# A change to a kernel

A Trainium2 kernel in Tile for eight cores. Each change is traced through the code before it is run; then its result is given, and at the end why.

## The inputs

From the reference program:

~~~python
D_MODEL = 1024
BATCH = 1
SEQ = 256
DEPTH = 2
GRID_W = 64
CTX_LEN = 256
ROPE_BASE = 10000.0
ROPE_DIM = 64
ROPE_FREQS = ROPE_DIM // 4
NORM_EPS = 1e-6
MASK_VALUE = -1e30
DIFF_HEADS = 4
DIFF_DIM = 64
DIFF_VDIM = 2 * DIFF_DIM
DIFF_QBLOCK = 128
HGRN_HEADS = 4
HGRN_DK = 128
HGRN_DV = 128
HGRN_CHUNK = 64
SWA_Q_HEADS = 8
SWA_KV_HEADS = 2
SWA_GROUP = SWA_Q_HEADS // SWA_KV_HEADS
SWA_DIM = 64
WINDOW = 128
SWA_BLOCK = 128
BRANCH_WIDTH = 512
N_BRANCHES = 3
D_FF = 4 * D_MODEL
SPLIT_SIZES = (DIFF_HEADS * 2 * DIFF_DIM, DIFF_HEADS * 2 * DIFF_DIM, DIFF_HEADS * DIFF_VDIM,
               HGRN_HEADS * HGRN_DK, HGRN_HEADS * HGRN_DK, HGRN_HEADS * HGRN_DK,
               HGRN_HEADS * HGRN_DV, HGRN_HEADS * HGRN_DV,
               SWA_Q_HEADS * SWA_DIM, SWA_KV_HEADS * SWA_DIM, SWA_KV_HEADS * SWA_DIM,
               N_BRANCHES * D_MODEL)
IN_WIDTH = sum(SPLIT_SIZES)
F32 = jnp.float32
kernel_name = "hybrid_diffattn_hgrn2_swa_dit"
def setup_float32(seed: int = 0) -> dict:
    key = jax.random.key(0)
    ks = jax.random.split(key, 17)
    def nrm(k, shape, scale):
        return jax.random.normal(k, shape, F32) * scale
    return {
        "x": nrm(ks[0], (BATCH, SEQ, D_MODEL), 1.0),
        "c": nrm(ks[1], (BATCH, D_MODEL), 1.0),
        "ctx": nrm(ks[2], (BATCH, CTX_LEN, D_MODEL), 1.0),
        "c_ctx": nrm(ks[3], (D_MODEL,), 1.0),
        "w_ada": nrm(ks[4], (DEPTH, D_MODEL, 6 * D_MODEL), 0.5 * D_MODEL ** -0.5),
        "b_ada": nrm(ks[5], (DEPTH, 6 * D_MODEL), 0.01),
        "norm_g": 1.0 + nrm(ks[6], (DEPTH, 4, D_MODEL), 0.02),
        "w_in": nrm(ks[7], (DEPTH, D_MODEL, IN_WIDTH), D_MODEL ** -0.5),
        "diff_lambda": nrm(ks[8], (DEPTH, 4, DIFF_DIM), 0.1),
        "diff_subln": 1.0 + nrm(ks[9], (DEPTH, DIFF_VDIM), 0.02),
        "hgrn_lb": nrm(ks[10], (DEPTH, 2, HGRN_HEADS * HGRN_DK), 0.1),
        "hgrn_norm": 1.0 + nrm(ks[11], (DEPTH, HGRN_DV), 0.02),
        "swa_sink": nrm(ks[12], (DEPTH, SWA_Q_HEADS), 0.5),
        "w_branch": nrm(ks[13], (DEPTH, N_BRANCHES, BRANCH_WIDTH, D_MODEL), BRANCH_WIDTH ** -0.5),
        "w_out": nrm(ks[14], (DEPTH, D_MODEL, D_MODEL), D_MODEL ** -0.5),
        "w_mlp_up": nrm(ks[15], (DEPTH, D_MODEL, D_FF), D_MODEL ** -0.5),
        "w_mlp_down": nrm(ks[16], (DEPTH, D_FF, D_MODEL), D_FF ** -0.5),
    }
def setup_float32(seed=0):
    import zlib
    import numpy as np
    out = dict(_drawn_inputs(seed))
    spreads = {}
    factors = {'norm_g': 3.203,
     'diff_lambda': 4.901,
     'diff_subln': 8.0,
     'hgrn_lb': 8.0,
     'hgrn_norm': 8.0,
     'swa_sink': 8.0}
    for name, (base, spread) in spreads.items():
        noise = np.random.default_rng([zlib.crc32(name.encode()), seed]).standard_normal(out[name].shape)
        drawn = base * np.exp(spread * noise) if base else spread * noise
        out[name] = __import__('jax').numpy.asarray(drawn.astype(out[name].dtype))
    for name, factor in factors.items():
        out[name] = (out[name] * factor).astype(out[name].dtype)
    return out
def setup_inputs():
    return {k: jnp.asarray(v).astype(jnp.bfloat16) for k, v in setup_float32(0).items()}
~~~

## The kernel

This version passes the check below. Parts that the changes do not touch are left out, as marked.

~~~python
import math
import numpy as np
import ml_dtypes
import concourse.bass as bass
import concourse.tile as tile
from concourse import mybir
BF = mybir.dt.bfloat16
F32 = mybir.dt.float32
F16 = mybir.dt.float16
U16 = mybir.dt.uint16
ACT = mybir.ActivationFunctionType
OP = mybir.AluOpType
# ... lines 13 to 17 left out
def _consts():
# ... lines 19 to 39 left out
    for m in (64, 32, 16, 8, 4):
# ... lines 41 to 45 left out
        masks.append((same & ~up_s & up_t).astype(np.float32))
# ... lines 47 to 50 left out
    mats.append(w)
    masks.append((same & (s <= t)).astype(np.float32))
# ... lines 53 to 62 left out
    for b_ in range(2):
        ind[idx, b_, 2 * (idx % 16) + b_] = 1.0
# ... lines 65 to 73 stand in the diff
    dr = pid % 2
    kvh = pid // 4
    pool = tc.alloc_tile_pool(name="main", bufs=1) if False else None
    with tc.sbuf_pool(name="w", bufs=1) as wp, tc.sbuf_pool(name="a", bufs=1) as ap, \
            tc.sbuf_pool(name="wk", bufs=2) as kp, tc.sbuf_pool(name="wq", bufs=4) as qp, tc.psum_pool(name="ps", bufs=8) as pp, \
            tc.manual_schedule(engines={mybir.EngineType.PE, mybir.EngineType.Activation, mybir.EngineType.DVE, mybir.EngineType.SP}):
        def ps(dt=F32):
            return pp.tile([128, 512], F32, name="ps", tag="b") if dt == F32 else pp.tile([128, 1024], BF, name="psb", tag="b")
        def bc(a, axis, n):
            a = a.unsqueeze(axis)
            shp = list(a.shape)
            shp[axis] = n
            return a.to_broadcast(shp)
        def dma(out, in_, gate=None):
            r = nc.sync.dma_start(out=out, in_=in_)
            if gate is not None:
                tc.add_manual_dep(r.ins, gate.ins.name, mybir.DependencyInfo(mybir.DependencyClass.Sync, mybir.DependencyReason.DATA), reason="prefetch window")
# ... lines 91 to 144 left out
        T.transpose(out=t1[:, 0:16], in_=prc[:], identity=ident[0:16, 0:16])
# ... lines 146 to 148 left out
        V.tensor_scalar(out=cc_[:], in0=t1[:, 0:16], scalar1=-80.0, scalar2=None, op0=OP.max)
        S.activation(out=ce[:], in_=cc_[:], func=ACT.Exp, scale=-1.0)
        V.tensor_scalar(out=ce[:], in0=ce[:], scalar1=1.0, scalar2=None, op0=OP.add)
        V.reciprocal(out=ct[:], in_=ce[:])
        cact = wp.tile([128, 8, 2], BF, name="cact")
        V.tensor_tensor(out=cact[:], in0=ct[:].rearrange("p (s k) -> p k s", s=2), in1=t1[:, 0:16].rearrange("p (s k) -> p k s", s=2), op=OP.mult)
        def ada_cols(ws):
            t = ps()
            for j, w in enumerate(ws):
                for k in range(8):
                    T.matmul(t[:, 2 * j:2 * j + 2], lhsT=w(k), rhs=cact[:, k, :], start=k == 0, stop=k == 7)
# ... lines 160 to 163 left out
        def exchange(pairs, **pat):
            with tc.collective(replica_groups=GROUPS, shared_outs=[o for o, _ in pairs], sems=len(pairs)) as cc:
                for (o, i), sem in zip(pairs, cc.sems):
# ... lines 167 to 172 stand in the diff
            exchange(pairs, rearrange=pat)
        def mod_tables(raw, l, ch, n, name):
# ... lines 175 to 177 left out
            last["mod"] = V.tensor_tensor(out=sh[:], in0=raw[:, 0:8, :], in1=bc(bT[:, o:o + 8], 2, 2), op=OP.add)
# ... lines 179 to 182 left out
        mods = {}
        last = {}
# ... lines 185 to 190 left out
        h0 = [ap.tile([128, 8, 256], BF, name=f"h0{q}", tag=f"hTa{q}") for q in range(2)]
# ... lines 192 to 238 left out
        T.transpose(out=t1[:, 0:96], in_=pr1[:], identity=ident[0:96, 0:96])
        T.transpose(out=t1[:, 128:192], in_=pr2[0:64, :], identity=ident[0:64, 0:64])
        V.tensor_copy(out=bT[:], in_=t1[:, 0:96])
        V.tensor_copy(out=gT[:, 0:64], in_=t1[:, 128:192])
        in_rstd(1)
        in_diag(1)
        mods[0, 0] = mod_tables(mAg[:].rearrange("p r (c s) -> p (r c) s", s=2), 0, 0, 0, "00")
# ... lines 246 to 254 left out
        def load_mlp(l, gate=None):
# ... lines 256 to 273 left out
        sink = wp.tile([128, 2], BF, name="sink")
# ... lines 275 to 286 left out
        for h in range(2):
            for q, nm in enumerate(("ctx", "x")):
                dma(out=xs[q * 64 + h * 32:q * 64 + h * 32 + 32, :], in_=ins[nm][0, bass.ds(pid * 32, 32), h * 512:(h + 1) * 512])
# ... lines 290 to 293 left out
        merge_w = {0: load_merge(0)}
        merge_w[0][2]((2,))
        mlp_w = {}
        sinkf = wp.tile([128, 2], F32, name="sinkf")
        lamp = ap.tile([128, 2, 2, 64], F32, name="lamp", tag="gr")
        lams = wp.tile([128, 4], F32, name="lams")
        lame = wp.tile([128, 4], F32, name="lame")
        sgn = wp.tile([128, 2], F32, name="sgn")
        lbd = wp.tile([128, 128], F32, name="lbd")
        lb1 = wp.tile([128, 128], F32, name="lb1")
        olb1 = wp.tile([128, 128], F32, name="olb1")
# ... lines 305 to 310 stand in the diff
            S.activation(out=lame[:], in_=lams[:], func=ACT.Exp)
            yield
            for l in range(2):
                li = 0.8 - 0.6 * math.exp(-0.3 * l)
# ... lines 315 to 320 stand in the diff
            V.tensor_scalar(out=lbd[:], in0=lbd[:], scalar1=-80.0, scalar2=None, op0=OP.max)
            S.activation(out=lbd[:], in_=lbd[:], func=ACT.Exp, scale=-1.0)
# ... lines 323 to 328 stand in the diff
            V.tensor_copy(out=gT[:, 64:68], in_=t[:, 64:68])
            for l in range(2):
# ... lines 331 to 336 stand in the diff
            R = ROWS[sg]
            st = kp.tile([128, 4], F32, name=f"st{sg[-1]}")
            sq = ap.tile([128, 512], BF, name=f"sq{sg[0]}")
            S.activation(out=sq[R], in_=xr[R], func=ACT.Square, accum_out=st[R, 3:4])
            return st
        def residual(sg, y, g2, st, norm=True):
# ... lines 343 to 348 left out
            S.activation(out=sq, in_=y, func=ACT.Square, accum_out=st[R, 0:1])
# ... lines 350 to 352 left out
            T.matmul(t[:, 0:1], lhsT=pair(R), rhs=st[R, 0:1], start=True, stop=True)
# ... lines 354 to 372 left out
            def update():
                V.scalar_tensor_tensor(out=x, in0=w, scalar=r[:, 0:1], in1=x, op0=OP.mult, op1=OP.add)
# ... lines 375 to 394 left out
            def add(q, e):
                last["h"] = V.tensor_tensor(out=mine[q][:, 2 * e:2 * e + 2], in0=tmp[q][:, 2 * e:2 * e + 2], in1=pj(sh, e, q), op=OP.add)
# ... lines 397 to 410 left out
            last["ada"] = V.tensor_copy(out=m1[:], in_=ada_cols(tiles_of(wad1, 4) + tiles_of(wad2, 2))[:, 0:12])
# ... lines 412 to 420 left out
        def mod_rest(l, n):
# ... lines 422 to 425 left out
            gq = kp.tile([128, 8, ns], F32, name="gq_")
# ... lines 427 to 432 left out
            for kk in range(4):
                for si, q in enumerate(sg):
                    for h in range(2):
                        r0 = q * 64 + h * 32
                        T.matmul(t[r0:r0 + 32, kk * 128:kk * 128 + 128], lhsT=gb[:, h * 4 + kk, si, :], rhs=ident, start=True, stop=True)
# ... lines 438 to 441 left out
        def mod_cols(l, n):
            key = (l, 0 if n == 0 else 1)
            ch = 0 if n == 0 else 3
            o = (ch - 2 * (1 - l)) * 8
# ... lines 446 to 452 stand in the diff
        def mixer(l, hs, post):
            full = l == 0
            i0 = 0 if full else 2
            wT, wN = win[l]
            NQ = 4 - i0
            qs = (0, 1) if full else (1,)
            parts = [(0, 1)] if full else [(1,), (0,)]
            nq = NQ * 128
            Y = ap.tile([128, NQ, 384], BF, name="Y")
            Yrt = ap.tile([32 * len(qs), 8, 384], BF, name="Yrt", tag="Yr")
# ... lines 463 to 469 left out
            qh = ap.tile([128, 512], BF, name="qh")
            rawk = ap.tile([128, 512], BF, name="rawk")
            rawq = ap.tile([128, 512], BF, name="rawq")
            gs = ap.tile([128, 8, 3, NQ * 16], BF, name="gs", tag="gs")
            gr = ap.tile([128, 8, 3, NQ * 16], BF, name="gr", tag="gr")
            St = ap.tile([128, 4, 128], BF, name="St")
            qd = ap.tile([128, 512], BF, name="qd")
            kd = ap.tile([128, 512], BF, name="kd")
            zf = zc[:].rearrange("p i f -> p (i f)")
# ... lines 479 to 488 stand in the diff
                    o = (q - sg[0]) * 256
                    for k in range(8):
                        T.matmul(t[:, o:o + 256], lhsT=w[:, KC[k], c0:c0 + width], rhs=hs[q][:, k, :], start=k == 0, stop=k == 7)
                return t
            def z_proj(q):
                t = ps()
                for kk in range(8):
                    for i in range(2):
                        T.matmul(t[:, i * 128:(i + 1) * 128], lhsT=hs[q][:, kk, i * 128:i * 128 + 128], rhs=wN[:, KC[kk], 0:128], start=kk == 0 and i == 0, stop=kk == 7 and i == 1)
                return t
            def z_chain(sg):
                tz = {q: z_proj(q) for q in sg}
                for q in sg:
                    sl = half(q)
                    V.tensor_scalar(out=zf[:, sl], in0=tz[q][:, 0:256], scalar1=-20.0, scalar2=None, op0=OP.max)
                    S.activation(out=u[:, sl], in_=zf[:, sl], func=ACT.Exp, scale=-1.0)
                yield
                for q in sg:
                    sl = half(q)
                    S.activation(out=L1[:, sl], in_=u[:, sl], func=ACT.Ln, bias=1.0)
                    if full:
                        V.tensor_tensor(out=zf[:, sl], in0=zf[:, sl], in1=L1[:, sl], op=OP.add)
                        V.tensor_copy(out=nf[:, sl], in_=L1[:, sl])
                    else:
                        V.tensor_tensor(out=v3(u[:, sl]), in0=v3(u[:, sl]), in1=bc(lb1[:], 1, 2), op=OP.mult)
                        V.tensor_tensor(out=zf[:, sl], in0=zf[:, sl], in1=L1[:, sl], op=OP.add)
                yield
                for q in sg:
                    sl = half(q)
                    if full:
                        S.activation(out=kn[:, sl], in_=zf[:, sl], func=ACT.Exp, scale=-1.0)
                    else:
                        kr = ap.tile([128, 512], F32, name="kr")
                        S.activation(out=u[:, sl], in_=u[:, sl], func=ACT.Ln, bias=1.0)
# ... lines 523 to 529 stand in the diff
                o = sg[0] * 256
                n = len(sg) * 256
# ... lines 532 to 538 stand in the diff
                V.tensor_scalar(out=c_[:, 0:n], in0=t[:, 0:n], scalar1=-80.0, scalar2=None, op0=OP.max)
# ... lines 540 to 542 left out
            def hq_proj():
                t = projT(256, qs)
                tq = ap.tile([128, 512], F32, name="tq", tag="kr")
                if full:
                    S.activation(out=tq[:, 0:nq], in_=t[:, 0:nq], func=ACT.Tanh, scale=0.5)
                    V.scalar_tensor_tensor(out=qh[:, 0:nq], in0=tq[:, 0:nq], scalar=1.0, in1=t[:, 0:nq], op0=OP.add, op1=OP.mult)
                else:
                    c_ = sigmoid(t, nq, "q")
# ... lines 551 to 557 stand in the diff
                n = len(sg) * 256
                o = sg[0] * 256 if key == "k" or full else 0
                S.activation(out=raw[:, o:o + n], in_=t[:, 0:n], func=ACT.Copy, scale=scale)
                yield
                if 1 in sg:
                    lo = o + n - 256
                    t2 = ps()
                    T.matmul(t2[:, 0:256], lhsT=swapm, rhs=raw[:, lo:lo + 256], start=True, stop=True)
                    rs = kp.tile([128, 256], BF, name="rs")
                    rc = kp.tile([128, 256], BF, name="rc")
                    V.tensor_tensor(out=rc[:], in0=raw[:, lo:lo + 256], in1=cosT, op=OP.mult)
# ... lines 569 to 575 stand in the diff
                    t = ps()
                    i_ = [2 * q + e for q in sg for e in range(2)]
                    for kk in range(8):
                        for n_, i in enumerate(i_):
                            T.matmul(t[:, n_ * w:(n_ + 1) * w], lhsT=hs[i // 2][:, kk, (i % 2) * 128:(i % 2) * 128 + 128], rhs=wN[:, KC[kk], c0:c0 + w], start=kk == 0 and n_ == 0, stop=kk == 7 and i == i_[-1])
                        if kk == 3:
# ... lines 582 to 588 stand in the diff
                for n_ in range(NQ):
                    i = i0 + n_
                    for k in range(8):
                        T.matmul(t[:, n_ * 64:(n_ + 1) * 64], lhsT=hs[i // 2][:, k, i % 2::2], rhs=wN[:, KC[k], 448:512], start=k == 0, stop=k == 7)
                gt_ = ap.tile([128, 256], F32, name="gt_")
                m = nq // 2
                yo = Y[:, :, 320:384]
                f3 = lambda a: a.rearrange("p (i f) -> p i f", f=64)
                if full:
                    S.activation(out=gt_[:, 0:m], in_=t[:, 0:m], func=ACT.Tanh, scale=0.5)
                    V.scalar_tensor_tensor(out=yo, in0=f3(gt_[:, 0:m]), scalar=1.0, in1=f3(t[:, 0:m]), op0=OP.add, op1=OP.mult)
                else:
                    c_ = sigmoid(t, m, "g")
# ... lines 602 to 608 stand in the diff
                for q in qs:
                    o = (q - qs[0]) * 256
                    for k in range(8):
                        T.matmul(t[:, o:o + 256], lhsT=wT[:, KC[k], 384 + 128 * j:512 + 128 * j], rhs=hs[q][:, k, :], start=k == 0, stop=k == 7)
                    if q == 0:
                        yield
                go = gs[:, :, j, :].rearrange("p s (i t) -> p i s t", t=32)
                v4 = lambda a: a.rearrange("p (i s t) -> p i s t", s=8, t=32)
                if full:
                    last["proj"] = S.activation(out=go, in_=v4(t[:, 0:nq]), func=ACT.Tanh, scale=0.5)
                else:
                    c_ = sigmoid(t, nq, "m")
                    yield
                    last["proj"] = S.activation(out=go, in_=v4(c_[:, 0:nq]), func=ACT.Exp, scale=-1.0)
                yield
            def m_send():
# ... lines 625 to 633 stand in the diff
                for n_ in range(NQ):
                    i = i0 + n_
                    T.matmul(t[:, n_ * 128:(n_ + 1) * 128], lhsT=nf[:, i * 128:(i + 1) * 128], rhs=cd[:, w, :], start=True, stop=True)
                return t
            def states():
                yield from need(("z", 0), ("z", 1), ("hv", 0), ("hv", 1))
                t = ps()
                T.matmul(t[:], lhsT=cd[:, 1, :], rhs=nf[:], start=True, stop=True)
                tt_ = ps()
                for i in range(4):
                    T.matmul(tt_[:, i:i + 1], lhsT=nf[:, i * 128:(i + 1) * 128], rhs=ones16[:], start=True, stop=True)
# ... lines 645 to 651 left out
                for i in range(4):
                    T.matmul(gk[:, i * 128:(i + 1) * 128], lhsT=kd[:, i * 128:(i + 1) * 128], rhs=Vt[:, i, 0:128], start=True, stop=True)
# ... lines 654 to 658 left out
                if full:
                    V.tensor_scalar(out=St[:, 0, :], in0=sg[:, 1, :], scalar1=bw, scalar2=None, op0=OP.mult)
                    V.tensor_scalar(out=St[:, 1, :], in0=sg[:, 0, :], scalar1=fw, scalar2=None, op0=OP.mult)
# ... lines 662 to 664 left out
                yield
# ... lines 666 to 672 stand in the diff
                t = decay(0)
# ... lines 674 to 680 stand in the diff
                t = decay(2 + lev)
                e = kp.tile([128, 512], BF, name="e")
                S.activation(out=e[:, 0:nq], in_=t[:, 0:nq], func=ACT.Exp)
                e2 = e
                if lev == 5:
                    e2 = ap.tile([128, 512], BF, name="e2")
                    S.activation(out=e2[:, 0:nq], in_=t[:, 0:nq], func=ACT.Exp, scale=-1.0)
                yield
                xq = kp.tile([128, 512], BF, name="xq")
                xk = kp.tile([128, 512], BF, name="xk")
                V.tensor_tensor(out=xq[:, 0:nq], in0=e[:, 0:nq], in1=qh[:, 0:nq], op=OP.mult)
                V.tensor_tensor(out=xk[:, 0:nq], in0=e2[:, 0:nq], in1=kq, op=OP.mult)
                yield
                g = ps()
                for n_ in range(NQ):
                    sl = slice(n_ * 128, (n_ + 1) * 128)
# ... lines 697 to 703 stand in the diff
                for e in range(2):
                    n_ = 2 * (q - qs[0]) + e
                    for c in range(2):
                        o0 = ((q - qs[0]) * 2 + c) * 128 + e
# ... lines 708 to 710 left out
                        T.matmul(oc, lhsT=Am[:, sl], rhs=Vt[:, ch, 0:128], start=True, stop=False)
                        T.matmul(oc, lhsT=qd[:, sl], rhs=St[:, ch, :], start=False, stop=True)
                n_ = 2 * (q - qs[0])
                last["y"] = S.activation(out=Y[:, n_:n_ + 2, 128:256], in_=t[:, 0:256].rearrange("p (i f) -> p i f", f=128), func=ACT.Copy, scale=0.5)
            def attn(n_, m):
                i = i0 + n_
                nk = 256 if i < 2 else 512
                ks = (0,) if i < 2 else (0, 1)
                yield from need(("q", i // 2), *[("k", q) for q in ks])
# ... lines 720 to 722 left out
                q0 = (n_ // 2) * 256 + i % 2
                T.matmul(t[:, 0:nk], lhsT=rawq[pr, q0:q0 + 255:2], rhs=rawk[pr, 0:nk], start=True, stop=not msk)
                if msk:
                    T.matmul(t[:, 256:512], lhsT=ident, rhs=tri[i % 2], start=False, stop=True)
                nm = qp.tile([128, 1], F32, name="nm")
                sm = qp.tile([128, 1], F32, name="sm")
                rc = qp.tile([128, 1], F32, name="rc_")
                yield
# ... lines 731 to 736 stand in the diff
                yield
                pb = qp.tile([128, 512], BF, name="pb")
                S.activation(out=pb[:, 0:nk], in_=t[:, 0:nk], func=ACT.Exp, bias=nm[:], accum_out=sm[:])
                if m == 1:
# ... lines 741 to 746 stand in the diff
                if m == 0:
                    V.tensor_tensor(out=rc[:], in0=rc[:], in1=sgn[:, l:l + 1], op=OP.mult)
                tp = ps(BF)
                for kt in range(nk // 128):
                    T.transpose(out=tp[:, kt * 128:(kt + 1) * 128], in_=pb[:, kt * 128:(kt + 1) * 128], identity=ident)
# ... lines 752 to 754 left out
                yield from need(*[("dv" if m == 0 else "sv", q) for q in ks])
# ... lines 756 to 759 left out
                for kt in range(nk // 128):
                    T.matmul(o[:, 0:dv], lhsT=pT[:, kt * 128:(kt + 1) * 128], rhs=Vt[:, kt, vc:vc + dv], start=kt == 0, stop=kt == nk // 128 - 1)
# ... lines 762 to 821 stand in the diff
            idn = ident[0:nt, 0:nt]
            n4 = 4 * nt
            t = ps()
            for b in range(2):
                for h in range(4):
                    o = (b * 4 + h) * nt
                    for c in range(2):
                        T.matmul(t[:, o:o + nt], lhsT=Yr[:, 2 * h + c, b * 128:(b + 1) * 128], rhs=idn, start=c == 0, stop=c == 1)
            t2 = ps()
            for b in range(2):
                for h in range(4):
                    o = (b * 4 + h) * nt
                    for c in range(2):
                        T.matmul(t2[c * 64:(c + 1) * 64, o:o + nt], lhsT=Yr[:, 2 * h + c, 256 + 64 * b:320 + 64 * b], rhs=idn, start=True, stop=True)
# ... lines 836 to 844 left out
            for v in range(2):
                T.matmul(ssq[v][:, 0:n4], lhsT=ones[:], rhs=sq[:, hv_[v]], start=True, stop=True)
# ... lines 847 to 850 left out
            gv = gr[:].rearrange("p r j t -> p (r j) t")
            mg = {j: ap.tile([128, 512], BF, name=f"mg{j}", tag=("kn", "nhi", "qd")[j]) for j in range(3)}
            def branch(j, c0, c1):
                z = ps()
                for ct in range(c0, c1):
                    for k in range(4):
                        T.matmul(z[:, ct * nt:(ct + 1) * nt], lhsT=wb[:, 4 * j + k, ct * 128:(ct + 1) * 128], rhs=yT[:, 4 * j + k, :], start=k == 0, stop=k == 3)
# ... lines 858 to 862 left out
            def acc(a, b_, c0, c1):
# ... lines 864 to 869 stand in the diff
            V.scalar_tensor_tensor(out=yv[:, n4:2 * n4], in0=t[:, n4:2 * n4], scalar=ysc[:, 2 * l + 1:2 * l + 2], in1=gtmp[:, 0:n4], op0=OP.mult, op1=OP.mult)
# ... lines 871 to 878 left out
            for v, z in enumerate(zs):
                gated(1, z, 4 * v, 4 * v + 4)
                acc(1, 0, 4 * v, 4 * v + 4)
                for k in range(4 * v, 4 * v + 4):
                    for si, q in enumerate(sg):
                        for h in range(2):
                            r0 = q * 64 + h * 32
                            T.matmul(y[r0:r0 + 32, :], lhsT=mg[1][:, k * nt + si * 32:k * nt + si * 32 + 32], rhs=wo[:, k, h * 512:(h + 1) * 512], start=k == 0, stop=k == 7)
            yield y
        def mlp(l, q, h):
# ... lines 889 to 891 left out
            for kk in range(8):
                for f in range(4):
                    T.matmul(tu[f // 2][:, (f % 2) * 256:(f % 2) * 256 + 256], lhsT=up[:, KC[kk], f * 128:(f + 1) * 128], rhs=h[:, kk, :], start=kk == 0 and f % 2 == 0, stop=kk == 7 and f % 2 == 1)
# ... lines 895 to 902 left out
            snd = ap.tile([128, 2, 2, 512], BF, name=f"snd{q}", tag=f"snd{q}")
            for h_ in range(2):
                for b in range(2):
                    t = ps()
                    for f in range(4):
                        T.matmul(t[:], lhsT=at[:, f, b::2], rhs=dn[:, f, h_ * 512:(h_ + 1) * 512], start=f == 0, stop=f == 3)
                    if b == 0:
                        V.tensor_copy(out=snd[:, h_, b, :], in_=t[:])
                    else:
                        last["snd"] = S.activation(out=snd[:, h_, b, :], in_=t[:], func=ACT.Copy)
# ... lines 913 to 921 stand in the diff
                    r0 = q * 64 + h_ * 32
                    T.matmul(y[r0:r0 + 32, :], lhsT=eb[:, b, :], rhs=rec[:, h_, b, :], start=b == 0, stop=b == 1)
# ... lines 924 to 932 stand in the diff
            if l == 0:
                G.tensor_copy(out=xr[:], in_=xs[:])
            st = stats_of(sg)
# ... lines 936 to 942 stand in the diff
            if l == 0:
                load_win(1, 2, win[1], gate=last["h"])
# ... lines 945 to 968 stand in the diff
            else:
                yield from run(residual((q,), o[-1], G2[l, 1], st, norm=False), o)
                xb = o[-1][0]
                fin = wp.tile([64, 8, 512], BF, name="fin", tag="wT")
                gather([(fin[h_ * 32:h_ * 32 + 32], xb[64 + h_ * 32:64 + h_ * 32 + 32, :]) for h_ in range(2)])
                for h_, e in ((0, nc.sync), (1, nc.scalar)):
                    e.dma_start(out=outs[0][0, :, h_ * 512:(h_ + 1) * 512].rearrange("(r t) f -> t r f", t=32), in_=fin[h_ * 32:h_ * 32 + 32, :, :])
            yield
        def aux():
            readout_scales()
            yield
            yield from mod_rest(0, 0)
            mod_cols(0, 2)
            yield
            yield from mod_rest(0, 2)
            mod_cols(1, 0)
            yield
            bounds()
            yield
# ... lines 988 to 1002 stand in the diff
~~~

## The check

Each version is built for the chip and then run in the instruction-level simulator with its race detector on. The run must end, and the outputs must be finite and agree with the reference within bounds. A version can fail by a data race, a semaphore race, a deadlock, NaN or inf, wrong values, a read of memory that it has not written, or a refusal by the build. The simulator fills memory that was never written with NaN and refuses most reads of bytes that still belong to an earlier tile. Tile gives a tile its slot at its first write; tiles of one tag take their slots in the order in which the code first writes them, while other ready work may be reordered; a deadlock over slots is found when the kernel is built.

## Change 1, to the kernel above

~~~diff
--- before.py
+++ after.py
@@ -65,9 +65,53 @@
     ind = ind.reshape(P, 64)
     b = lambda a: np.ascontiguousarray(a).astype(ml_dtypes.bfloat16)
     return b(cbf), np.ascontiguousarray(cdir).astype(np.float16), np.ascontiguousarray(cf), np.ascontiguousarray(fl), b(ind)
+BLOCK = object()
+class Clock:
+    def __init__(self):
+        self.free = {"PE": 0.0, "ACT": 0.0, "DVE": 0.0, "POOL": 0.0}
+        self.t = 0.0
+        self.end = 0.0
+        self.pe_end = 0.0
+    def op(self, eng, cost):
+        ready = self.t if eng == "PE" else max(self.t, self.pe_end)
+        start = max(self.free[eng], ready)
+        self.free[eng] = start + cost
+        end = start + cost + 0.15
+        self.end = max(self.end, end)
+        if eng == "PE":
+            self.pe_end = max(self.pe_end, end)
+    def step(self, g):
+        self.end, self.pe_end = self.t, 0.0
+        v = next(g)
+        self.t = max(self.t, self.end)
+        return v
+class Meter:
+    def __init__(self, eng, clock, name):
+        self._e, self._c, self._n = eng, clock, name
+    def __getattr__(self, nm):
+        f = getattr(self._e, nm)
+        def call(*a, **k):
+            out = k.get("out", a[0] if a else None)
+            if out is not None and hasattr(out, "shape"):
+                n = 1
+                for d in list(out.shape)[1:]:
+                    n *= d
+                wide = any(getattr(x, "dtype", None) == F32 for x in list(a) + list(k.values()))
+                if self._n == "PE":
+                    f32 = getattr(k.get("rhs"), "dtype", None) == F32
+                    c = max(n, 56) * 0.0005 * (4 if f32 else 1) * (0.5 if out.shape[0] <= 64 else 1)
+                elif self._n == "ACT":
+                    c = 0.1 + 0.00083 * n + (0.093 if "accum_out" in k else 0) + (1.3 if nm == "preload_act_table_set" else 0)
+                else:
+                    c = 0.07 + n * (0.00105 if wide else 0.0005)
+                self._c.op(self._n, c)
+            return f(*a, **k)
+        return call
 def kernel(tc, ins, outs):
     nc = tc.nc
-    V, S, G, T = nc.vector, nc.scalar, nc.gpsimd, nc.tensor
+    G = nc.gpsimd
+    clock = Clock()
+    V, S, T = Meter(nc.vector, clock, "DVE"), Meter(nc.scalar, clock, "ACT"), Meter(nc.tensor, clock, "PE")
     cbf_d, cdir_d, cf_d, fl_d, ind_d = [nc.inline_tensor(a, name=n) for a, n in zip(_consts(), ("cbf", "cdir", "cff", "cfl", "cind"))]
     pid = nc.sync.partition_id()
     hd = pid // 2
@@ -167,6 +211,8 @@
                     cc.remote_dma_broadcast_einops(o, i, remote_sem=sem, **pat)
                 for (o, i), sem in zip(pairs, cc.sems):
                     cc.wait_inc(sem, 16, acquire=[o])
+            nb = sum(math.prod(list(o.shape)) * (4 if o.dtype == F32 else 2) for o, _ in pairs)
+            clock.free["POOL"] = clock.end = max(clock.free["POOL"], clock.t, clock.end) + 1.6 + nb / 360e3
         def gather(pairs, pat="R p f -> S p R f"):
             exchange(pairs, repeat=pat)
         def alltoall(pairs, pat):
@@ -305,6 +351,7 @@
         ysc = wp.tile([128, 4], F32, name="ysc")
         def scalars():
             V.tensor_copy(out=sinkf[:], in_=sink[:])
+            gdone["sink"] = clock.end
             for l in range(2):
                 V.tensor_tensor(out=lamp[:, l], in0=lamr[:, l, 0::2, :], in1=lamr[:, l, 1::2, :], op=OP.mult)
             V.tensor_reduce(out=lams[:], in_=lamp[:].rearrange("p l v d -> p (l v) d"), axis=AX.X, op=OP.add)
@@ -315,6 +362,7 @@
                 V.tensor_tensor(out=sgn[:, l:l + 1], in0=lame[:, 2 * l + 1:2 * l + 2], in1=lame[:, 2 * l:2 * l + 1], op=OP.subtract)
                 V.tensor_scalar(out=sgn[:, l:l + 1], in0=sgn[:, l:l + 1], scalar1=-li, scalar2=bw, op0=OP.add, op1=OP.mult)
                 V.tensor_tensor(out=sgn[:, l:l + 1], in0=sgn[:, l:l + 1], in1=fw, op=OP.add)
+            gdone["sgn"] = clock.end
             yield
         def bounds():
             V.tensor_tensor(out=lbd[:], in0=lbr[:, 1, :], in1=lbr[:, 0, :], op=OP.subtract)
@@ -323,6 +371,7 @@
             V.tensor_scalar(out=olb1[:], in0=lbd[:], scalar1=1.0, scalar2=None, op0=OP.add)
             V.reciprocal(out=lb1[:], in_=olb1[:])
             V.tensor_scalar(out=olb1[:], in0=lb1[:], scalar1=-1.0, scalar2=1.0, op0=OP.mult, op1=OP.add)
+            gdone["lb"] = clock.end
         def readout_scales():
             t = ps(BF)
             T.transpose(out=t[:, 0:68], in_=pr2[:], identity=ident[0:68, 0:68])
@@ -331,6 +380,7 @@
                 li = 0.8 - 0.6 * math.exp(-0.3 * l)
                 V.tensor_scalar(out=ysc[:, 2 * l:2 * l + 1], in0=gT[:, 64 + l:65 + l], scalar1=0.5 * (1.0 - li), scalar2=None, op0=OP.mult)
                 V.tensor_scalar(out=ysc[:, 2 * l + 1:2 * l + 2], in0=gT[:, 66 + l:67 + l], scalar1=0.25, scalar2=None, op0=OP.mult)
+            gdone["ysc"] = clock.end
         xr = ap.tile([128, 512], F32, name="xr")
         ROWS = {(0, 1): slice(0, 128), (0,): slice(0, 64), (1,): slice(64, 128)}
         def stats_of(sg):
@@ -446,7 +496,10 @@
             mods[key] = mod_tables(adar[l][:, o:o + 16, :], l, ch, n, f"{l}{n}")
         Am = ap.tile([128, 512], BF, name="Am")
         G.memset(Am[:], 0.0)
-        active = []
+        gdone = {}
+        streams = []
+        def spawn(g, prio, delay=0.0):
+            streams.append([max(clock.t, clock.end) + delay, prio, g, False])
         def chain(*gens):
             for g in gens:
                 yield from g
@@ -479,10 +532,15 @@
             v3 = lambda a: a.rearrange("p (i f) -> p i f", i=2)
             half = lambda q: slice(q * 256, q * 256 + 256)
             kq = kTt[:, i0 * 128:512]
-            done = set()
+            done = {}
+            def mark(k):
+                done[k] = max(clock.t, clock.end)
             def need(*keys):
-                while not all(k in done for k in keys):
-                    yield
+                both = lambda: {**gdone, **done}
+                while not all(k in both() for k in keys):
+                    yield BLOCK
+                d = both()
+                clock.t = max([clock.t] + [d[k] for k in keys])
             def projT(c0, sg, w=wT, width=128):
                 t = ps()
                 for q in sg:
@@ -523,7 +581,7 @@
                         S.activation(out=kr[:, sl], in_=zf[:, sl], func=ACT.Exp, scale=-1.0)
                         V.tensor_tensor(out=nf[:, sl], in0=L1[:, sl], in1=u[:, sl], op=OP.subtract)
                         V.tensor_tensor(out=v3(kn[:, sl]), in0=v3(kr[:, sl]), in1=bc(olb1[:], 1, 2), op=OP.mult)
-                    done.add(("z", q))
+                    mark(("z", q))
                 yield
             def kn_T(sg):
                 t = ps(BF)
@@ -532,7 +590,7 @@
                 for i in range(n // 128):
                     T.transpose(out=t[:, i * 128:(i + 1) * 128], in_=kn[:, o + i * 128:o + (i + 1) * 128], identity=ident)
                 V.tensor_copy(out=kTt[:, o:o + n], in_=t[:, 0:n])
-                done.add("kT")
+                mark("kT")
                 yield
             def sigmoid(t, n, nm):
                 c_ = kp.tile([128, 256], F32, name="sgc")
@@ -551,7 +609,7 @@
                     yield
                     S.activation(out=tq[:, 0:nq], in_=c_[:, 0:nq], func=ACT.Exp, scale=-1.0)
                     V.scalar_tensor_tensor(out=qh[:, 0:nq], in0=tq[:, 0:nq], scalar=2.0, in1=t[:, 0:nq], op0=OP.mult, op1=OP.mult)
-                done.add("qh")
+                mark("qh")
                 yield
             def rotary(raw, c0, sg, scale, key):
                 t = projT(c0, sg)
@@ -569,7 +627,7 @@
                     V.tensor_tensor(out=rs[:], in0=t2[:, 0:256], in1=sinT, op=OP.mult)
                     V.tensor_tensor(out=raw[:, lo:lo + 256], in0=rc[:], in1=rs[:], op=OP.add)
                 for q in sg:
-                    done.add((key, q))
+                    mark((key, q))
                 yield
             def values(sg, which=("hv", "dv", "sv")):
                 for c0, w, nm in ((128, 128, "hv"), (256, 128, "dv"), (384, 64, "sv")):
@@ -582,7 +640,7 @@
                             yield
                     S.activation(out=Vt[:, i_[0]:i_[-1] + 1, c0 - 128:c0 - 128 + w], in_=t[:, 0:len(i_) * w].rearrange("p (i f) -> p i f", f=w), func=ACT.Copy)
                     for q in sg:
-                        done.add((nm, q))
+                        mark((nm, q))
                     yield
             def g_gate():
                 t = ps()
@@ -602,7 +660,7 @@
                     yield
                     S.activation(out=gt_[:, 0:m], in_=c_[:, 0:m], func=ACT.Exp, scale=-1.0)
                     V.scalar_tensor_tensor(out=yo, in0=f3(gt_[:, 0:m]), scalar=2.0, in1=f3(t[:, 0:m]), op0=OP.mult, op1=OP.mult)
-                done.add("g")
+                mark("g")
                 yield
             def m_gate(j):
                 t = ps()
@@ -625,9 +683,12 @@
                 alltoall([(gr[:].rearrange("p r j t -> p r (j t)"), gs[:].rearrange("p s j t -> p (s j t)"))], "R p (S f) -> S p R f")
                 if full:
                     yield from ada_rest()
-                    merge_w[0][2]((0, 1, 3, 4), gate=last["ada"])
+                    merge_w[0][2]((0, 1), gate=last["ada"])
                 else:
+                    while 1 not in merge_w:
+                        yield BLOCK
                     merge_w[1][2]((4,), gate=last["proj"])
+                mark("sent")
                 yield
             def decay(w):
                 t = ps()
@@ -666,7 +727,7 @@
                 V.scalar_tensor_tensor(out=sc[:], in0=sg[:, 1, :], scalar=al[:, 0:1], in1=sc[:], op0=OP.mult, op1=OP.add)
                 V.scalar_tensor_tensor(out=St[:, 2, :], in0=sc[:], scalar=al[:, 3:4], in1=s2[:, 0, :], op0=OP.mult, op1=OP.add)
                 V.scalar_tensor_tensor(out=St[:, 3, :], in0=sc[:], scalar=al[:, 2:3], in1=s2[:, 1, :], op0=OP.mult, op1=OP.add)
-                done.add("St")
+                mark("St")
                 yield
             def qdecay():
                 yield from need(("z", 1), "qh")
@@ -674,7 +735,7 @@
                 S.activation(out=qd[:, 0:nq], in_=t[:, 0:nq], func=ACT.Exp)
                 yield
                 V.tensor_tensor(out=qd[:, 0:nq], in0=qd[:, 0:nq], in1=qh[:, 0:nq], op=OP.mult)
-                done.add("qd")
+                mark("qd")
                 yield
             def level(lev):
                 yield from need(("z", 1), "qh", "kT")
@@ -697,7 +758,7 @@
                     T.matmul(g[:, sl], lhsT=xk[:, sl], rhs=xq[:, sl], start=True, stop=True)
                 yield
                 V.copy_predicated(out=Am[:, 0:nq].rearrange("p (i f) -> p i f", f=128), mask=bc(cd[:, 8 + lev, :].bitcast(U16), 1, NQ), data=g[:, 0:nq].rearrange("p (i f) -> p i f", f=128))
-                done.add(("lev", lev))
+                mark(("lev", lev))
                 yield
             def hgrn_out(q):
                 t = ps()
@@ -731,6 +792,7 @@
                 if m == 0:
                     V.tensor_reduce(out=nm[:], in_=t[:, 0:nk], axis=AX.X, op=OP.max, negate=True)
                 else:
+                    yield from need("sink")
                     mx = qp.tile([128, 1], F32, name="mx")
                     V.tensor_reduce(out=mx[:], in_=t[:, 0:nk], axis=AX.X, op=OP.max)
                     V.tensor_scalar(out=nm[:], in0=mx[:], scalar1=sinkf[:, l:l + 1], scalar2=-1.0, op0=OP.max, op1=OP.mult)
@@ -741,6 +803,8 @@
                     se = qp.tile([128, 1], F32, name="se")
                     S.activation(out=se[:], in_=sinkf[:, l:l + 1], func=ACT.Exp, bias=nm[:])
                 yield
+                if m == 0:
+                    yield from need("sgn")
                 if m == 1:
                     V.tensor_tensor(out=sm[:], in0=sm[:], in1=se[:], op=OP.add)
                 V.reciprocal(out=rc[:], in_=sm[:])
@@ -762,60 +826,61 @@
                 yield
                 yc = 0 if m == 0 else 256
                 S.activation(out=Y[:, n_, yc:yc + dv], in_=o[:, 0:dv], func=ACT.Copy, scale=rc[:])
-                done.add(("a", n_, m))
+                mark(("a", n_, m))
                 yield
             def finish():
-                yield from need("g", "St", "qd", *[("lev", v) for v in range(6)], *[("a", n_, m) for n_ in range(NQ) for m in range(2)])
+                yield from need("g", "sent", "St", "qd", *[("lev", v) for v in range(6)], *[("a", n_, m) for n_ in range(NQ) for m in range(2)])
                 for q in reversed(qs):
                     hgrn_out(q)
                 alltoall([(Yrt[32 * (q - qs[0]):32 * (q - qs[0]) + 32], Y[:, 2 * (q - qs[0]):2 * (q - qs[0]) + 2, :]) for q in reversed(qs)], "R (S t) b f -> S (t b) R f")
-                active.insert(0, post(l, qs, Yrt, gr))
+                spawn(post(l, qs, Yrt, gr), 0)
                 if not full:
                     mlp_w[1] = load_mlp(1, gate=last["y"])
                 else:
-                    active.append(aux())
+                    spawn(aux(), 1)
                     S.preload_act_table_set(NAT)
+                    merge_w[0][2]((3, 4), gate=last["y"])
                     mlp_w[0] = load_mlp(0, gate=last["y"])
                     win[1] = load_win(1, 0)
                     load_win(1, 1, win[1])
                 yield
             at_ = [attn(n_, m) for n_ in reversed(range(NQ)) for m in range(2)]
+            def wait_seg(q):
+                while q not in hs:
+                    yield BLOCK
+                clock.t = max(clock.t, hs["t", q])
             if full:
-                for _ in z_chain((0, 1)):
-                    pass
-                for g in (hq_proj(), ):
-                    for _ in g:
-                        pass
-                gk_, gq_ = rotary(rawk, 128, (0, 1), 1.0, "k"), rotary(rawq, 0, (0, 1), 0.125, "q")
-                next(gk_)
-                for _ in kn_T((0, 1)):
-                    pass
-                next(gq_)
-                next(gk_)
-                next(gq_)
-                for _ in scalars():
-                    pass
-                return [
-                    chain(values((0, 1))), chain(m_gate(0), m_gate(1), m_gate(2), m_send(), g_gate()),
-                    chain(level(0), level(3)), chain(states(), level(1), level(4)), chain(level(2), level(5), qdecay()),
-                    chain(*at_[0::4]), chain(*at_[1::4]), chain(*at_[2::4]), chain(*at_[3::4]), finish()]
-            def seg_need(q):
-                while q not in hs:
-                    yield
-            def lat_side():
-                yield from seg_need(1)
-                yield from chain(z_chain((1,)))
-                yield from chain(kn_T((1,)))
-                yield from values((1,))
-            def lat_proj():
-                yield from seg_need(1)
-                yield
-                yield from chain(hq_proj(), rotary(rawk, 128, (1,), 1.0, "k"), rotary(rawq, 0, (1,), 0.125, "q"), m_gate(0), m_gate(1), m_gate(2), m_send(), g_gate())
-            def ctx_side():
-                yield from seg_need(0)
-                yield from chain(z_chain((0,)), rotary(rawk, 128, (0,), 1.0, "k"), values((0,)))
-            return [lat_side(), lat_proj(), ctx_side(), chain(level(0), level(2), level(4), qdecay()), chain(level(1), level(3), level(5)), states(),
-                    *at_, finish()]
+                at0 = lambda t, g, p: streams.append([t, p, g, False])
+                at0(13.0, z_chain((0, 1)), 0)
+                at0(14.0, hq_proj(), 1)
+                at0(14.5, chain(need(("z", 0), ("z", 1)), kn_T((0, 1))), 0)
+                at0(15.0, rotary(rawk, 128, (0, 1), 1.0, "k"), 1)
+                at0(16.0, rotary(rawq, 0, (0, 1), 0.125, "q"), 1)
+                at0(19.0, values((0, 1)), 3)
+                at0(23.0, chain(m_gate(0), m_gate(1), m_gate(2), m_send()), 5)
+                at0(24.0, g_gate(), 6)
+                at0(23.0, scalars(), 5)
+                for i, gs_ in enumerate(((level(0), level(3)), (states(), level(1), level(4)), (level(2), level(5), qdecay()))):
+                    at0(17.0, chain(*gs_), 1)
+                for i in range(4):
+                    at0(17.0, chain(*at_[i::4]), 2)
+                at0(30.0, finish(), 0)
+                return
+            on = lambda q, *g: chain(wait_seg(q), *g)
+            spawn(on(1, z_chain((1,)), kn_T((1,))), 0)
+            spawn(on(1, hq_proj()), 1)
+            spawn(on(1, rotary(rawk, 128, (1,), 1.0, "k"), rotary(rawq, 0, (1,), 0.125, "q"), values((1,))), 2)
+            spawn(on(1, m_gate(0), m_gate(1), m_gate(2), m_send()), 5)
+            spawn(on(1, g_gate()), 6)
+            spawn(on(0, z_chain((0,))), 0)
+            spawn(on(0, rotary(rawk, 128, (0,), 1.0, "k"), values((0,))), 0)
+            spawn(chain(level(0), level(3)), 3)
+            spawn(chain(level(1), level(4), qdecay()), 3)
+            spawn(chain(level(2), level(5)), 3)
+            spawn(states(), 1)
+            for g in at_:
+                spawn(g, 1)
+            spawn(finish(), 0)
         def merge(l, sg, Yr, gr):
             wb, wo, _ = merge_w[l]
             nt = 32 * len(sg)
@@ -864,6 +929,8 @@
                 sl = slice(c0 * nt, c1 * nt)
                 V.tensor_tensor(out=mg[a][:, sl], in0=mg[a][:, sl], in1=mg[b_][:, sl], op=OP.add)
             yield
+            while "ysc" not in gdone:
+                yield BLOCK
             z2 = branch(2, 0, 8)
             V.scalar_tensor_tensor(out=yv[:, 0:n4], in0=t[:, 0:n4], scalar=ysc[:, 2 * l:2 * l + 1], in1=rs_[:, 0:n4], op0=OP.mult, op1=OP.mult)
             V.tensor_tensor(out=gtmp[:, 0:n4], in0=rs_[:, n4:2 * n4], in1=t2[:, n4:2 * n4], op=OP.mult)
@@ -913,9 +980,7 @@
                     if not (h_ == 1 and b == 1):
                         yield
             alltoall([(rec[:, h_], snd[:, h_]) for h_ in range(2)], "R (S t) b f -> S (R t) b f")
-            flags.add((l, "snd"))
-            for _ in range(3):
-                yield
+            yield
             y = ps()
             for h_ in range(2):
                 for b in range(2):
@@ -924,9 +989,9 @@
             yield y
         def run(g, out, stop=False):
             for v in g:
-                if v is not None:
+                if v is not None and v is not BLOCK:
                     out.append(v)
-                yield
+                yield v if v is BLOCK else None
         h1 = {}
         flags = set()
         def post(l, sg, Yr, gr):
@@ -936,7 +1001,7 @@
             o = []
             yield from run(merge(l, sg, Yr, gr), o)
             while (l, 0) not in G2 or (l, 1) not in mods:
-                yield
+                yield BLOCK
             yield from run(residual(sg, o[-1], G2[l, 0], st), o)
             xb, r2, update = o[-1]
             h = exchange_h(sg, xb, r2, mods[l, 1], "hTb")
@@ -945,24 +1010,23 @@
                 load_win(1, 3, win[1], gate=last["h"])
             update()
             for q in reversed(sg):
-                active.insert(1 - q, post2(l, q, h[q], stats_of((q,))))
+                spawn(post2(l, q, h[q], stats_of((q,))), 0 if q == 1 else 1, 0.0 if q == 1 else 2.0)
             yield
         def post2(l, q, h, st):
-            while q == 0 and (l, "snd") not in flags:
-                yield
             o = []
             yield from run(mlp(l, q, h), o, stop=True)
             while (l, 1) not in G2:
-                yield
+                yield BLOCK
             if l == 0:
-                while (1, 0) not in mods:
-                    yield
+                while (1, 0) not in mods or "lb" not in gdone:
+                    yield BLOCK
                 yield from run(residual((q,), o[-1], G2[l, 1], st), o)
                 xb, r2, update = o[-1]
                 h1.update(exchange_h((q,), xb, r2, mods[1, 0], "hTa"))
+                h1["t", q] = clock.end
                 if q == 1:
                     update()
-                    active.extend(mixer(1, h1, post))
+                    mixer(1, h1, post)
                 else:
                     merge_w[1] = load_merge(1)
                     merge_w[1][2]((2, 0, 1, 3), gate=last["h"])
@@ -988,15 +1052,22 @@
             yield from mod_rest(1, 0)
             mod_cols(1, 2)
             yield from mod_rest(1, 2)
-        def drive(stop=None):
-            n = 0
-            while active and not (stop and stop()):
-                n += 1
-                assert n < 3000
-                for g in list(active):
-                    try:
-                        next(g)
-                    except StopIteration:
-                        active.remove(g)
-        active += mixer(0, {0: h0[0][:], 1: h0[1][:]}, post)
-        drive()
+        clock.free.update(PE=13.0, ACT=14.0, DVE=14.0, POOL=10.0)
+        mixer(0, {0: h0[0][:], 1: h0[1][:]}, post)
+        while streams:
+            runnable = [e for e in streams if not e[3]]
+            assert runnable
+            now = clock.free["PE"]
+            e = min(runnable, key=lambda e: (max(e[0], now), e[1], e[0]))
+            clock.t = e[0]
+            try:
+                e[3] = clock.step(e[2]) is BLOCK
+                e[0] = clock.t
+                ended = False
+            except StopIteration:
+                streams.remove(e)
+                ended = True
+            if not e[3] or ended:
+                for o in streams:
+                    if o is not e:
+                        o[3] = False
~~~

### Trace

1. Hunks in order.
- Top: `Clock`, `Meter`, `BLOCK`; V, S and T become wrappers that add a cost and then call the same engine method. No buffer.
- `exchange` adds a time estimate only.
- `scalars`, `bounds`, `readout_scales` record `gdone` keys.
- `active` becomes `streams`; `done` becomes a dict; `need` yields BLOCK and also looks in `gdone`.
- `m_send` loads merge parts (0, 1) only; parts (3, 4) move to `finish`; layer 1 waits for `merge_w[1]`; the key "sent" is new.
- `attn` waits for "sink" and "sgn"; `finish` waits for "sent".
- Layer 0 and layer 1 stream lists are rewritten: in layer 1 `hq_proj`, the m gates and `g_gate` are separate streams, and three level streams replace two.
- `merge` waits for "ysc"; the `(l, "snd")` flag and three yields go; the driver picks by time and priority.

2. `Meter`. Does the wrapper break a call? `out = k.get("out", a[0] if a else None)` covers `T.matmul(t[...], lhsT=...)`; `preload_act_table_set(NAT)` has no shape and is skipped. `return f(*a, **k)` keeps `.ins` for `last[...]`. `nc.sync` and `nc.scalar` in `e.dma_start` are unwrapped. `math.prod(list(o.shape))` and `o.dtype` are taken from views of tiles. No operand changes, so no new engine rule arises.

3. Clock state. The clock lives in Python at build time, so all eight cores get one program and collectives keep one order on every core.

4. Driver livelock. A stream that polls with a plain yield at an unchanged time would be picked for ever. The printed polls (`need`, `wait_seg`, G2, mods, "ysc", `merge_w`) all yield BLOCK, and `run` passes it on: `yield v if v is BLOCK else None`. `mod_rest` and `ada_rest` are partly left out and not guessed at.

5. Lost wake-up. A step that sets a key and then returns BLOCK would wake nobody. `mark` in `z_chain`, `kn_T`, `rotary`, `values`, `level`, `states` is followed by a plain `yield`; `aux` yields after `readout_scales`, after `mod_cols(0, 2)`, after `mod_cols(1, 0)` and after `bounds`. `merge_w[1]` is set in `post2` just before its plain `yield`. A finished stream wakes all through `ended`.

6. Reads that lost their fixed order.
- `sinkf`: `need("sink")` stands before `scalar1=sinkf`. `sgn`: `need("sgn")` stands before the multiply.
- `lb1`, `olb1`: `"lb" not in gdone` holds `post2` before `mixer(1, ...)`.
- `ysc`: the loop in `merge` stands before `z2`.
- Parts (3, 4) of the merge weights: their DMAs are traced in the same `finish` step that spawns `post`, so before `wo` is read.
- Layer 0 `kn_T`: `need(("z", 0), ("z", 1))` stands in front.
- `adar`: "sent" stands after `ada_rest`, and `aux` is spawned after it.
- `hs["t", q]`: `h1["t", q] = clock.end` follows `h1.update` in one step.
These reads are ordered.

7. Tag "gr" (one slot): `lamp` in `scalars` must be written before `gr` in `m_send`. Both start at 23.0 with priority 5. The m chain is first in the list, takes one step, and its time rises; `scalars` at 23.0 then wins the tie on `e[0]`. Its first step writes and reduces `lamp`; `gr` comes at least five m steps later. Order kept.

8. Weights of layer 1 over layer 0. `load_win(1, 0)` is traced in `finish`, which needs g, sent, all levels and all attention; those imply z, qh, k, q and the values. Every layer 0 reader is traced before it.

9. Tag "sgc" (`kp`, two slots), layer 1. Once one chain used it; now `hq_proj`, the m chain and `g_gate` may. Three held together would close a cycle: the third DVE write waits for the ACT read of the first, behind the third's own ACT ops. Run from t0: z takes PE to 1.0; hq (priority 1) to 2.0, its next time about 2.9; rotary (priority 2) to 3.0; at 3.0 hq is ready and goes ahead of m (5) and g (6). So hq has read its `c_` before g writes; at most m and g hold one each. Two slots suffice on this estimate.

10. Tag "e" (`kp`, two slots), layer 1. Three level streams unblock together: decay is 0.13 us of PE each, and level 0's next time is about 0.7 us on, so exp0, exp1, exp2 are traced in a row. exp2 on ACT waits until the DVE multiply of level 0 has read e. That multiply is traced later. Is there a cycle? Alone, no: DVE needs only exp0. A cycle closes if a DVE op traced between exp2 and that multiply waits, directly or not, for a later ACT op, as by reading its result. Such same-step pairs exist: `g_gate`'s second step (`gt_`, then `scalar_tensor_tensor`) and `z_chain((0,))` step 2 (`L1`, then the add). Inside `tc.manual_schedule` ACT and DVE issue their instructions in the order written, so it would be a deadlock, found when the kernel is built.

11. Does one fall in that window? Levels have priority 3, `g_gate` 6; `g_gate` is taken only while level 0 is not ready, about 0.35 us, and an m projection step of 1 us of PE fills it as readily. `z_chain((0,))` waits for the exchange of segment 0, normally after the early levels. The exact times depend on left-out costs. Open, though narrow. In layer 0 `states()` stands before level 1, so only two levels start together.

12. PSUM, eight banks. `level` frees its decay tile in the same step and holds g over one yield; `attn` holds t over two or three; `values` and `m_gate` one each. Nine is conceivable, all at once unlikely. `merge` blocked on "ysc" holds `t`, `t2` and perhaps `ssq`, and `aux` needs one more: within eight.

13. `mlp` without the flag. q = 0 now starts after q = 1's first step. `snd` is tagged per q; the tags of `at` and `rec` are left out, so a slot collision there cannot be decided. The matmul of y on received data still follows `alltoall`, whose wait acquires `rec`.

14. Weighing. No value, race or unwritten read turns up: each read with a lost order waits on a key or, like that of `wo`, is traced after its write. The only faults left are slot cycles (steps 10, 12, 13), possible and not shown. The riskiest new access is the third `e`; the DVE multiply that needs only exp0 closes it unless a DVE op ahead of it waits for a later ACT op. The forecast is a pass, with a deadlock as the alternative.

Verdict before the run: it passes the check (chance of passing: 64 in 100).

### Result

The version passed the check.

## Why change 1 passed

A near version read memory that it had not written, or went out of bounds:

~~~text
concourse.bass_interp.WorkerFailure: Worker process crashed during simulation: 1 (exit code 1), 2 (exit code 1), 3 (exit code 1), 4 (exit code 1), 5 (exit code 1), 6 (exit code 1), 7 (exit code 1), 8 (exit code 1)
Worker 1 raised RuntimeError: Attempt to read data for sbuf tensor sinkf_310 (id: 51) accessed memory that's uninitialized
(The other workers' errors are in this exception's `raised`, and on stderr.)
~~~

From that version to this one (the hunks that bear on the fault; 8 others are left out):

~~~diff
--- before.py
+++ after.py
@@ -352,4 +352,5 @@
         def scalars():
             V.tensor_copy(out=sinkf[:], in_=sink[:])
+            gdone["sink"] = clock.end
             for l in range(2):
                 V.tensor_tensor(out=lamp[:, l], in0=lamr[:, l, 0::2, :], in1=lamr[:, l, 1::2, :], op=OP.mult)
@@ -493,4 +497,5 @@
         Am = ap.tile([128, 512], BF, name="Am")
         G.memset(Am[:], 0.0)
+        gdone = {}
         streams = []
         def spawn(g, prio, delay=0.0):
@@ -532,7 +537,9 @@
                 done[k] = max(clock.t, clock.end)
             def need(*keys):
-                while not all(k in done for k in keys):
+                both = lambda: {**gdone, **done}
+                while not all(k in both() for k in keys):
                     yield BLOCK
-                clock.t = max([clock.t] + [done[k] for k in keys])
+                d = both()
+                clock.t = max([clock.t] + [d[k] for k in keys])
             def projT(c0, sg, w=wT, width=128):
                 t = ps()
@@ -783,4 +793,5 @@
                     V.tensor_reduce(out=nm[:], in_=t[:, 0:nk], axis=AX.X, op=OP.max, negate=True)
                 else:
+                    yield from need("sink")
                     mx = qp.tile([128, 1], F32, name="mx")
                     V.tensor_reduce(out=mx[:], in_=t[:, 0:nk], axis=AX.X, op=OP.max)
~~~

The weakest place is the new stream order of layer 0. The earlier kernel ran `for _ in scalars():` to its end before it returned the attention streams, so `sinkf` was written first in program order. Now attention starts with `at0(17.0, chain(*at_[i::4]), 2)` and the writer with `at0(23.0, scalars(), 5)`. The driver's key is the later of the stream's own time and the PE time, then priority, so an unblocked attention stream can go first before 23.0 and, once the PE time has reached both streams' times, wins on priority after it.

An `m == 1` stream can then issue `scalar1=sinkf[:, l:l + 1]` before `V.tensor_copy(out=sinkf[:], in_=sink[:])` has been issued. A write issued later gives the read nothing to wait for. The near version lacked the wait, and its message names `sinkf_310` as read while uninitialized; that this `tensor_scalar` is the reader is likely, since the message names no instruction.

Here `yield from need("sink")` stands before the read, `gdone["sink"] = clock.end` is set right after the copy, and `need` looks in `{**gdone, **done}`. The wait can be met: `scalars` blocks on nothing, and the plain `yield` after its first part wakes the blocked streams. The order rule comes from the code, the symptom from the message. The simulator's pass says nothing of the chip.

The trace in hindsight. The forecast was right. Step 6 decided it: `need("sink")` stands before `scalar1=sinkf`; step 7 shows that `scalars` gets its turn.

Step 1 is false in "the `(l, "snd")` flag and three yields go": `for _ in range(3):` with its `yield` becomes one `yield`, so three become one.

The recounts hold: 0.128 us of PE per layer 1 decay, about 0.74 us to level 0's next turn, six `m_gate` steps before `m_send`.

Step 12 is false for layer 1 where it lets `m_gate` hold its PSUM tile over one yield: there `qs` is `(1,)`, and `t` is last read inside `sigmoid`, before any `yield`.

The pass settles steps 9 to 13 for this schedule: no deadlock over the slots of "e", "sgc", the `mlp` tiles or PSUM. Steps 9, 11, 12 and 13 rested partly on left-out lines (the body of `sigmoid`, the tags in `mlp`) or on estimated times.

To carry over. When a set-up routine that ran to its end before the other streams becomes a stream of its own, check for every tile it writes that each reader outside it waits on a key set after that write is issued or is otherwise traced after its write, and that the writer can run without that reader.
